# A change to a kernel

A Trainium2 kernel in raw Bass. Each change is traced through the code before it is run; then its result is given, and at the end why.

## The inputs

From the reference program:

~~~python
D_MODEL = 1024
BATCH = 1
SEQ = 256
DEPTH = 1
NSA_HEADS = 8
NSA_KV_GROUPS = 2
NSA_HEADS_PER_GROUP = NSA_HEADS // NSA_KV_GROUPS
NSA_HEAD_DIM = 64
CMP_BLOCK = 32
CMP_STRIDE = 16
CMP_RATIO = CMP_BLOCK // CMP_STRIDE
CMP_HIDDEN = 256
SLC_BLOCK = 64
SLC_TOPK = 16
WINDOW = 512
Q_BLOCK = 128
GLA_HEADS = 4
GLA_KEY_DIM = 64
GLA_VAL_DIM = 128
GLA_RANK = 16
GLA_TAU = 16.0
GLA_CHUNK = 64
MOE_GROUPS = 4
MOE_EXPERTS_PER_GROUP = 8
MOE_N_EXPERTS = MOE_GROUPS * MOE_EXPERTS_PER_GROUP
MOE_TOPK = 2
MOE_D_FF = 512
ROPE_THETA = 10000.0
EPS = 1e-6
NEG_INF = -1e30
FORCED_SCORE = 1e4
NSA_Q_W = NSA_HEADS * NSA_HEAD_DIM
NSA_KV_W = NSA_KV_GROUPS * NSA_HEAD_DIM
GLA_QK_W = GLA_HEADS * GLA_KEY_DIM
GLA_V_W = GLA_HEADS * GLA_VAL_DIM
IN_SPLITS = (NSA_Q_W,) + (NSA_KV_W,) * 6 + (3 * NSA_HEADS, GLA_QK_W, GLA_QK_W, GLA_V_W, GLA_RANK, GLA_V_W, D_MODEL, D_MODEL)
IN_WIDTH = sum(IN_SPLITS)
DEPTH_2 = 2
GRID_W = 64
CTX_LEN = 256
NORM_EPS = 1e-6
HEAD_DIM = 64
A_HEADS = 8
def setup_inputs(seed=0):
    out = dict(first_inputs(seed))
    for name, value in second_inputs(seed + 1).items():
        if name != "x":
            out[name + "_2"] = value
    return out
def setup_inputs(seed=0):
    import zlib
    import numpy as np
    out = dict(_drawn_inputs(seed))
    spreads = {}
    factors = {'cmp_pos_k': 8.0,
     'cmp_b1_k': 8.0,
     'cmp_b2_k': 8.0,
     'cmp_pos_v': 3.959,
     'cmp_b1_v': 8.0,
     'cmp_b2_v': 5.321,
     'gla_norm_g': 3.635,
     'b_grp': 3.368,
     'b_exp': 6.514,
     'g_final': 2.736,
     'ada_b_2': 7.038,
     'norm_g_2': 8.0,
     'a_sink_2': 8.0,
     'b_q_norm_g_2': 8.0,
     'b_w_uq_2': 4.258,
     'b_kv_norm_g_2': 8.0,
     'c_rpb_2': 8.0}
    for name, (base, spread) in spreads.items():
        noise = np.random.default_rng([zlib.crc32(name.encode()), seed]).standard_normal(out[name].shape)
        drawn = base * np.exp(spread * noise) if base else spread * noise
        out[name] = __import__('jax').numpy.asarray(drawn.astype(out[name].dtype))
    for name, factor in factors.items():
        out[name] = (out[name] * factor).astype(out[name].dtype)
    return out
~~~

## The kernel

This version passes the check below. Parts that the changes do not touch are left out, as marked.

~~~python
from collections import namedtuple
from contextlib import ExitStack
import numpy as np
import concourse.bass as bass
from concourse import mybir
from concourse.alu_op_type import AluOpType as ALU
F32 = mybir.dt.float32
F32R = mybir.dt.float32r
I32 = mybir.dt.int32
U32 = mybir.dt.uint32
ACT = mybir.ActivationFunctionType
X = mybir.AxisListType.X
# ... lines 13 to 15 left out
GROUP = 4
# ... lines 17 to 23 left out
CONST = [("ident", 128), ("nhalf", 16), ("inv", 32), ("desc", 8), ("iota", 64), ("pick", 2), ("minus", 1), ("sel", 120), ("bd", 8), ("fold", 30), ("causal", 256),
# ... lines 25 to 27 left out
Tile = namedtuple("Tile", "v src full n slot")
# ... lines 29 to 34 left out
def bc(ap, axis, n):
# ... lines 36 to 38 left out
    return a.to_broadcast(shape)
class Banks:
    def __init__(self, ps, full, evac):
        self.ps, self.full, self.evac = ps, full, evac
# ... lines 43 to 92 left out
def rows_at(v, n):
    if isinstance(v, tuple):
# ... lines 95 to 107 left out
class Weights:
    def __init__(self, views, sems, source, over):
        self.views, self.sems, self.source, self.over = views, sems, source, over
        self.ring, self.side = None, ""
        self.fours, self.context = None, None
        self.n = [0] * len(views)
        self.tiles, self.order, self.last, self.ahead_of, self.fresh = {}, [], {}, {}, {}
        self.done, self.ends = {}, {}
    def take(self, name):
        ring = self.fours if name[0] in "GUD" else self.context if self.context and name.startswith("ctx/") else self.ring
        key, src, i = (self.side, name), self.source[name.split("/")[-1]], ring.next()
        if isinstance(self.views[i], tuple):
            self.n[i] += 16 * len(self.views[i])
            v, s, at = [], [], 0
            for y in self.views[i]:
                x = y.shape[1] // src.shape[2]
                v.append(shaped(y, (src.shape[0], x, src.shape[2])))
                s.append(src[:, at:at + x, :])
                at += x
            self.tiles[key] = Tile(tuple(v), tuple(s), self.sems[i], self.n[i], i)
        else:
            self.n[i] += 16
            self.tiles[key] = Tile(shaped(self.views[i], src.shape), src, self.sems[i], self.n[i], i)
# ... lines 131 to 153 left out
def build(nc, d, out):
    with ExitStack() as ctx:
        sems = {}
        def sem(name):
            if name not in sems:
                sems[name] = ctx.enter_context(nc.semaphore(name))
            return sems[name]
        def sb(name, shape, dt=F32):
            return ctx.enter_context(nc.sbuf_tensor(name, shape, dt))
        ps = [ctx.enter_context(nc.psum_tensor(f"ps{i}", [128, 512], F32)) for i in range(8)]
# ... lines 164 to 184 left out
        class Region:
            def __init__(self, lo, hi):
                self.at, self.hi = lo, hi
            def __call__(self, name, shape, dt=F32):
# ... lines 189 to 191 left out
                with ExitStack() as s:
                    if self.at:
                        s.enter_context(nc.sbuf_tensor(f"under_{name}", [128, self.at], F32))
# ... lines 195 to 301 left out
        ident = C("ident")
# ... lines 303 to 319 left out
        source = {"sm": d["w_sm"]}
        def quarters(name, src):
            for c in range(4):
                source[f"{name}.{c}"] = src[:, 2 * c:2 * c + 2, :]
# ... lines 324 to 337 left out
        for c in range(4):
            if c < 2:
                source[f"kvc.{c}"] = d["w_kvc"][:, 4 * c:4 * c + 4, :]
            source[f"w1k.{c}"] = d["w1k"][:, 4 * c:4 * c + 4, :]
            source[f"w1v.{c}"] = d["w1v"][:, 4 * c:4 * c + 4, :]
            for x in range(2):
                source[f"bias{c}.{x}"] = d["bias"][c // 2][:, 4 * (c % 2) + 2 * x:4 * (c % 2) + 2 * x + 2, :]
        for l in range(2):
            for c in range(6):
                quarters(f"ada{l}{c}", d["w_ada"][l, c])
        for n, rows_ in (("nsa", "(k p) n -> p k n"), ("gla", "(p k) n -> p k n")):
            for c in range(2):
                for x in range(2):
                    source[f"p{n}{c}.{x}"] = d["w_proj_" + n].rearrange(rows_, k=4)[:, 2 * x:2 * x + 2, c * 512:c * 512 + 512]
        for k in range(3):
            source[f"uq.{k}"] = d["b_w_uq"].rearrange("(p k) n -> p k n", k=3)[:, k:k + 1, :]
        for k in range(2):
            source[f"ukv.{k}"] = d["b_w_ukv"].rearrange("(p k) n -> p k n", k=2)[:, k:k + 1, :]
        for x in range(32):
            y, a = x // GROUP, x % GROUP
# ... lines 358 to 364 stand in the diff
        lev0, amask0 = const_o["lev"][0], const_o["amask"][0]
        ring += [rt[:, :, :].rearrange("p a b -> p (a b)"), cst[:, lev0:lev0 + SLOT], cst[:, amask0:amask0 + SLOT]]
        EXTRA, EXTRA_FOUR = (28, 29, 30, 31), 32
        CONTEXT, FOURS, ONCE_FOURS = (12, 19, 20, 21), (EXTRA_FOUR, 13, 14, 15), (16, 17, 18, 33, 35)
        EARLY_FOURS = (17, 18)
        TWO_HALVES, GROW, PIECES = 33, 34, 35
        w_full = [sem(f"w{i}") for i in range(len(ring))]
        OTHER = {22 + x: 13 + x for x in range(6)}
        over = {13: (0, 1, 2, 3), 14: (4, 5, 6, 7), 15: (8, 9, 10, 11)}
        over.update({22 + x: (2 + x,) for x in range(6)})
        extra = [Region(EXTRA_AT + x * SLOT, EXTRA_AT + 4 * SLOT)(f"w_{EXTRA[x]}", [128, SLOT]) for x in range(4)]
        extra.append(Region(EXTRA_AT, EXTRA_AT + 4 * SLOT)(f"w_{EXTRA_FOUR}", [128, 4 * SLOT]))
        over[EXTRA_FOUR] = EXTRA
        extra.append((grow[:, :, :].rearrange("p i n -> p (i n)"), bSPT[:, 3:7, :].rearrange("p i n -> p (i n)")))
        extra.append(growc)
        extra.append((vT[:, 4:8, :].rearrange("p k t -> p (k t)"), junk, *(places_[:, i, 16:32, :].rearrange("p e j -> p (e j)") for i in range(2)),
                      ckc[:, :, :].rearrange("p i n -> p (i n)"), cqc[:, :, :].rearrange("p i n -> p (i n)")[:, 0:512]))
        W = Weights([x if isinstance(x, tuple) else x[:, :] for x in ring + ring[2:8] + extra], w_full + w_full[13:19] + [sem(f"w{x}") for x in (*EXTRA, EXTRA_FOUR, TWO_HALVES, GROW, PIECES)], source, over)
        W.ring = Ring(*EXTRA[1:], *range(10), EXTRA[0])
# ... lines 384 to 408 left out
        S1, S2 = Split("s1", ab0), Split("s2", ab1)
# ... lines 410 to 418 left out
        def rest_splits(e, who, sp, name, more=0):
            upto = min(sp.names.index(name) + 1 + more, len(sp.names))
            for j in range(sp.at.get(who, 0), upto):
                if sp.on_pool[j] == (who == "pool"):
                    w = W[sp.names[j]]
                    e.wait_ge(sp.whole, j + 1)
                    e.tensor_tensor(sp.b(j), w.v, sp.a(j).bitcast(F32), ALU.subtract).then_inc(sp.parts[j % NAB], 1)
                    W.release(sp.names[j], sp.parts[j % NAB], j // NAB + 1)
            sp.at[who] = max(upto, sp.at.get(who, 0))
# ... lines 428 to 477 left out
        def mm(e, out_, pairs, start=True, stop=True):
            for i, (l, r) in enumerate(pairs):
                ins = e.matmul(out_, l, r, start=start and i == 0, stop=stop and i == len(pairs) - 1)
            return ins
        def pe_to_T(e, name, cols, nk, ring_, *need):
            for s, v in need:
                e.wait_ge(s, v)
            for k0 in range(0, nk, 4):
                t = bank.take(ring_, name)
                free(e, t)
                for k in range(min(4, nk - k0)):
                    ins = e.transpose(t.ps[:, k * 128:k * 128 + 128], cols(k0 + k), ident)
# ... lines 490 to 497 left out
        def pe_norm(e, name, i, diag_, need, ring_):
            e.wait_ge(*need)
            rv = h[:, i, :].rearrange("p (d k) -> p k d", k=8)
            for k0 in (0, 4):
                t = bank.take(ring_, name)
                free(e, t)
                for k in range(4):
                    ins = e.matmul(t.ps[:, k * 128:(k + 1) * 128], rv[:, k0 + k, :], diag_, start=True, stop=True)
                ins.then_inc(t.full, 1)
        def dve_norm(e, name, n, a, b2=None):
            for k0 in (0, 4):
                t = bank[name][2 * n + k0 // 4]
# ... lines 510 to 514 left out
                e.tensor_tensor(x, blocks(t), bc(a[:, k0:k0 + 4], 2, 128), ALU.mult).then_inc(t.evac, 1)
                if b2 is not None:
                    e.wait_ge(t.evac, t.n)
                    e.tensor_tensor(x, x, bc(b2[:, k0:k0 + 4], 2, 128), ALU.add).then_inc(mixed, 1)
        def act_norm(e, name, n, i, A, shifted):
            for k0 in (0, 4):
                t = bank[name][2 * n + k0 // 4]
# ... lines 522 to 526 left out
                e.activation(A[:, k0:k0 + 4, i * 128:(i + 1) * 128], bT[:, (c - 1) % 3, :].rearrange("p (k t) -> p k t", k=4),
                             ACT.Copy).then_inc(upper, 1)
        def norm_part(e, c, i, A, B):
            k0 = 4 * ((c - 1) % 2)
            o = (slice(None), slice(k0, k0 + 4), slice(i * 128, (i + 1) * 128))
# ... lines 532 to 562 left out
        def pe_attend(e, at, ring_, need):
# ... lines 564 to 566 left out
            for step in range(at.n + 4):
# ... lines 568 to 577 left out
                if 0 <= i < at.n:
# ... lines 579 to 582 left out
                    for c in range(0, u["nk"], 128):
                        ins = e.transpose(t.ps[:, c:c + 128], at.P[:, i % 3, c:c + 128], ident)
# ... lines 585 to 588 left out
                if 0 <= i < at.n:
# ... lines 590 to 593 left out
                    mm(e, t.ps[:, 0:64], [(at.T[:, i % 3, j * 128:(j + 1) * 128], v) for j, v in enumerate(u["v"])]).then_inc(t.full, 1)
        def dve_attend(e, at, steps, bias_ready=None):
            for step in range(at.n + 4):
                yield
                i = step - 1 + at.soon
                if 0 <= i < at.n:
# ... lines 600 to 607 left out
                    elif u["mode"] == "biased":
# ... lines 609 to 621 left out
                    elif u["mode"] == "biased":
# ... lines 623 to 635 left out
        def act_attend(e, at):
            for step in range(at.n + 4):
                yield
                i = step - 1 + at.soon
                if 0 <= i < at.n:
# ... lines 641 to 649 left out
                    else:
                        src = at.S[:, i % 2, 0:nk] if u["mode"] == "masked" else t.ps[:, 0:nk]
                        ins = e.activation(p[:, 0:nk], src, ACT.Exp, bias=m[:, 1:2], scale=sc, accum_out=m[:, 2:3])
                        if u["mode"] == "plain":
                            ins.then_inc(t.evac, 1)
                        elif not at.sink:
# ... lines 656 to 708 left out
        def pe_idle(e, t, n, x):
            for _ in range(n):
                e.matmul(t.ps[:, 0:256], ident, x, start=True, stop=True)
# ... lines 712 to 717 left out
        def pe_pairs(e, at, need=(), idle=0):
# ... lines 719 to 721 left out
            for step in range(at.n + 2):
# ... lines 723 to 737 left out
                if 0 <= p < at.n:
                    turned[p] = []
                    for hp in range(2):
# ... lines 741 to 745 left out
                        for c in range(4):
                            ins = e.transpose(t.ps[:, c * 128:c * 128 + 128], bP[:, (2 * p + hp) % 3, c * 128:c * 128 + 128], ident)
# ... lines 748 to 751 left out
                if p >= 0:
# ... lines 753 to 755 left out
                    if not draining:
                        e.wait_ge(rec_wide, at.rec0 + p + 1)
                        e.transpose(t.ps[:, 128:256], rec_cols[p % 2][:, :], ident)
# ... lines 759 to 764 left out
                    if draining:
                        e.wait_ge(rec_wide, at.rec0 + p + 1)
                        ins = e.transpose(t.ps[:, 128:256], rec_cols[p % 2][:, :], ident)
# ... lines 768 to 799 left out
        def act_pairs(e, at, more=None):
            for step in range(at.n + 1):
                if step < at.n:
                    m = st[:, step % 4, :]
                    for hp in range(2):
# ... lines 805 to 810 left out
                        src = bS[:, hp, :] if at.masked else t.ps[:, :]
                        ins = e.activation(bP[:, u % 3, :], src, ACT.Exp, bias=m[:, hp:hp + 1], scale=-1.0, accum_out=m[:, 2 + hp:3 + hp])
# ... lines 813 to 827 left out
        def pool_pairs(e, at, before_=None):
            for step in range(at.n):
# ... lines 830 to 842 left out
                e.tensor_tensor(m[:, 4:6], m[:, 2:4], C("minus").to_broadcast([128, 2]), ALU.pow).then_inc(pair_rec, 1)
# ... lines 844 to 859 left out
        def pe_modulations(e, ring):
            for l in range(2):
                for c in range(6):
# ... lines 863 to 881 left out
                    for j in range(4):
                        ins = e.transpose(g.ps[:, j * 128:(j + 1) * 128], part[:, j * 128:(j + 1) * 128], ident)
# ... lines 884 to 923 left out
        def pool_decayed(e):
            for l, m in enumerate(STEPS):
                for j in range(2):
                    v = cum[:, j, :].rearrange("p (n a m) -> p n a m", a=2, m=m)
                    mid = v[:, :, 0, m - 1:m].to_broadcast([128, 128 // m, m])
# ... lines 929 to 961 left out
        def pe_decayed(e, ring):
# ... lines 963 to 995 left out
            for i in range(2):
                t = bank.take(ring, "gla_o")
                free(e, t)
                for hh in range(4):
# ... lines 1000 to 1003 left out
                    ins = mm(e, t.ps[:, v], pairs)
# ... lines 1005 to 1068 left out
        def pe_nsa(e, ring, last):
# ... lines 1070 to 1082 left out
            def turn(p):
                i = NSA_PAIRS[p][1]
                turned[p] = [bank.take(ring, "nsa_t") for _ in range(2)]
                for hp, t in enumerate(turned[p]):
                    free(e, t)
                    e.wait_ge(nsa_norm, 2 * p + hp + 1)
                    for c in range(0, 256 * (i + 1), 128):
                        ins = e.transpose(t.ps[:, c:c + 128], NSA_P[(2 * p + hp) % 4][:, c:c + 128], ident)
# ... lines 1091 to 1168 left out
        def pool_nsa(e):
            def roots(p):
# ... lines 1171 to 1173 left out
                G_.did(e.tensor_tensor(m[:, 0:4], m[:, 4:8], C("minus").to_broadcast([128, 4]), ALU.pow))
# ... lines 1175 to 1235 left out
        def pe_first(e):
# ... lines 1237 to 1243 left out
            j = S1.add("sm")
            a, b = S1.a(j), S1.b(j)
            t = bank.take(ALL, "sm")
# ... lines 1247 to 1262 left out
            for i in range(2):
                ins = e.matmul(t.ps[:, i * 128:(i + 1) * 128], rsx[:, i:i + 1].to_broadcast([128, 128]), ident, start=True, stop=True)
# ... lines 1265 to 1268 left out
            for i in range(2):
                ins = e.transpose(t.ps[:, i * 32:i * 32 + 24], gateT[32:56, i * 128:(i + 1) * 128], ident[32:56, 32:56])
# ... lines 1271 to 1295 left out
            e.wait_ge(*emptied("sm"))
# ... lines 1297 to 1332 left out
            for m in range(2):
# ... lines 1334 to 1338 left out
                for g in range(2):
                    ins = mm(e, t.ps[0:15, g * 64:g * 64 + 64], [(hid[:, m, c, 15 * g:15 * g + 15], w2[:, c, :]) for c in range(2)])
# ... lines 1341 to 1346 left out
            for g in range(2):
                ins = e.transpose(t.ps[:, g * 16:g * 16 + 15], kcr[0:15, g, :, :].rearrange("p a r -> p (a r)"), ident[0:15, 0:15])
# ... lines 1349 to 1367 left out
            for i in range(2):
# ... lines 1369 to 1371 left out
                e.transpose(t.ps[0:120, 0:128], rt[:, i, 0:120], ident).then_inc(t.full, 1)
# ... lines 1373 to 1426 left out
        def act_upper(e, name, i, A, n0):
            for k0 in (0, 4):
                t = bank[name][n0 + k0 // 4]
                e.wait_ge(t.full, t.n)
                e.activation(A[:, k0:k0 + 4, i * 128:(i + 1) * 128], blocks(t), ACT.Copy).then_inc(upper_out, 1)
        upper_out = sem("upper_out")
        n_upper = Count()
        def dve_lower(e, name, i, A, B, n0):
            for k0 in (0, 4):
                t = bank[name][n0 + k0 // 4]
                o = (slice(None), slice(k0, k0 + 4), slice(i * 128, (i + 1) * 128))
                e.wait_ge(upper_out, n_upper.up())
                e.tensor_tensor(B[o], blocks(t), A[o].bitcast(F32), ALU.subtract).then_inc(t.evac, 1)
        def act_first(e):
            e.wait_ge(load_x, 32)
            A_.did(e.activation(junk, h[:, 0, :], ACT.Square, scale=1.0 / 32.0, accum_out=ss[:, 0:1]))
            act_splits(e, S1, "sm")
# ... lines 1444 to 1447 left out
            act_splits(e, S1, "sm", 2)
            t = bank["sm"][0]
# ... lines 1450 to 1523 left out
        def dve_lin(e, sp, name, outs=(), more=3):
            rest_splits(e, "dve", sp, f"{name}.3", more)
# ... lines 1526 to 1537 left out
            e.tensor_tensor(dst1, a, b, ALU.subtract)
            ins = e.tensor_tensor(dst2, c, f, ALU.add)
            if done is None:
                V_.did(ins)
            else:
                ins.then_inc(done, 1)
        def own_half(e, dst, which, i, name, n=4):
            t = bank[name][i]
            e.wait_ge(t.full, t.n)
            for hp in range(2):
                o = slice(64 * hp, 64 * hp + 64)
                ins = e.tensor_copy(dst[o, hp, which, i * 128:(i + 1) * 128], blocks(t, n)[o])
            ins.then_inc(t.evac, 1)
        def chain(ins):
            V_.did(ins)
            V_.after()
        def dve_first(e):
# ... lines 1555 to 1562 stand in the diff
            dve_lin(e, S1, "gqk")
            t = bank["rsrow"][0]
            e.wait_ge(t.full, t.n)
            e.tensor_copy(rsrow[:, :], t.ps[:, 0:256]).then_inc(t.evac, 1)
            e.wait_ge(t.evac, t.n)
            t = bank["sm"][0]
            e.wait_ge(act_made, GATE_COPIED)
            e.tensor_tensor(alow[:, :], t.ps[0:16, 0:256], rsrow[0:16, :], ALU.mult).then_inc(t.evac, 1)
            for j, t in enumerate(bank["gqk"]):
                e.wait_ge(t.full, t.n)
                e.scalar_tensor_tensor(out=qk[:, j, :], in0=t.ps[:, 0:256], scalar=0.125 if j < 2 else 1.0, in1=rsrow[:, :],
                                       op0=ALU.mult, op1=ALU.mult).then_inc(t.evac, 1)
            e.wait_ge(load1, 48)
            chain(e.tensor_copy(posf[:, :], post[:, :]))
            chain(e.tensor_tensor(ang[:, :, :], bc(C("inv"), 1, 3), bc(posf[:, :], 2, 32), ALU.mult))
            twopi = 2.0 * np.pi
            hi = float(np.float32(np.round(twopi * 128) / 128))
# ... lines 1580 to 1596 left out
            rest_splits(e, "dve", S1, "kvc.1", 3)
            e.wait_ge(cleared, YN_ZERO)
            for m, t in enumerate(bank["kvc"]):
# ... lines 1600 to 1606 left out
                for g in range(2):
                    for jp in range(2):
                        p0 = 64 * jp
                        src = bS[p0:p0 + 64, g ^ jp, 0:256].rearrange("p (n s) -> p s n", s=16)
                        for half in range(2):
                            ins = e.tensor_tensor(Bt[p0:p0 + 64, m, 8 * half:8 * half + 8, 15 * g:15 * g + 15], src[:, jp:16:2, half:half + 15],
                                                  bc(pos[p0:p0 + 64, 8 * half:8 * half + 8], 2, 15), ALU.add)
                if m == 0:
                    V_.did(ins)
                    rest_splits(e, "dve", S1, "gr.3")
# ... lines 1617 to 1632 left out
            for i in range(2):
                rest_splits(e, "dve", S1, f"m10.{i}")
# ... lines 1635 to 1653 left out
            rest_splits(e, "dve", S1, "m01.0")
# ... lines 1655 to 1664 left out
            rest_splits(e, "dve", S1, "m01.1")
# ... lines 1666 to 1669 left out
            rest_splits(e, "dve", S1, "m01.2")
# ... lines 1671 to 1678 left out
            rest_splits(e, "dve", S1, "m01.3")
# ... lines 1680 to 1710 left out
            rest_splits(e, "dve", S1, "m11.2")
            for c in range(2):
                sm = grows if c == 0 else xsm
# ... lines 1714 to 1716 left out
                for i in range(2):
# ... lines 1718 to 1724 left out
                    e.tensor_tensor(o, t.ps[:, :], sm[:, i, 0, :], ALU.mult).then_inc(t.evac, 1)
                    if c == 1 and i == 0:
                        rest_splits(e, "dve", S1, "out0.1")
                        dve_context_norm(e)
                        rest_splits(e, "dve", S1, "out0.2")
# ... lines 1730 to 1732 left out
                    e.tensor_tensor(bS[:, 0, :], g.ps[:, :], sm[:, i, 1, :], ALU.mult).then_inc(g.evac, 1)
# ... lines 1734 to 1743 left out
        def pool_first(e):
# ... lines 1745 to 1762 left out
            rest_splits(e, "pool", S1, "m10.3")
            e.wait_ge(*use("krT"))
            e.memset(Am[:, :, :, :], 0.0).then_inc(cleared, 1)
            for i in range(2):
                e.wait_ge(c_sum, i + 1)
                G_.did(e.tensor_tensor(st[:, 2 + i, :], st[:, 2 + i, :], C("minus").to_broadcast([128, 8]), ALU.pow))
                G_.after()
                if i == 0:
                    e.wait_ge(*emptied("sm"))
# ... lines 1772 to 1778 left out
        cscaled, kd_ready, cnsink = sem("clow_scaled"), sem("ckd_ready"), sem("cnsink")
        crows, cka_zero = sem("crows"), sem("cka_zero")
        cadded, cdiag = sem("cadded"), sem("cdiag")
        half_used = sem("half_used")
        halves = Count()
        rowsc = cqc[:, :, :].rearrange("p i n -> p (i n)")[:, 0:768].rearrange("p (i h r) -> p i h r", i=2, h=4)
        kdc = cS[:, 0, :].rearrange("p (g a r) -> p g a r", g=2, a=2)
        scratch = ZOc[:, 0, 0:512]
        cjunk = ZOc[:, 1, :]
        gfin_row = Uc[:, 0:4, :].rearrange("p k t -> p (k t)")
        Uc2 = xs[:, :, :].rearrange("p i n -> p (i n)").rearrange("p (k t) -> p k t", k=8)
        def diagc(i):
            return cT[:, 0, i * 128:(i + 1) * 128]
        def used_up(name, ins):
            ins.then_inc(half_used, 1)
            W.release(name, half_used, halves.up())
        def pe_row_bcast(e, name, col, ring):
            for k0 in (0, 4):
# ... lines 1797 to 1803 stand in the diff
            return [dv[:, k0:k0 + 4, :] for k0 in (0, 4)]
        def act_rows(e, name, dst, n=0):
            for t, o in zip(bank[name][n:n + 2], row_places(dst)):
                e.wait_ge(t.full, t.n)
                e.activation(o, blocks(t), ACT.Copy).then_inc(t.evac, 1)
        def pe_last_quarter(e, name, cols, U=Uc):
            w = W[f"ctx/{name}.3"]
            e.wait_ge(w.full, w.n)
            for i, t in enumerate(bank["ctx/" + name]):
                for k in range(2):
                    ins = e.matmul(t.ps[:, 0:cols], U[:, 6 + k, i * 128:(i + 1) * 128], w.v[:, k, 0:cols], start=False, stop=k == 1)
                ins.then_inc(t.full, 1)
        def pe_plain_lin(e, name, cols, U=Uc, ring=FOUR, put_off=False):
            use_ = [bank.take(ring, "ctx/" + name) for _ in range(2)]
            for c in range(4):
                w = W[f"ctx/{name}.{c}"]
                if c == 3 and put_off:
                    W.release(f"ctx/{name}.3", use_[1].full, use_[1].n)
# ... lines 1822 to 1859 left out
        def pe_context_heads(e, name, need):
            for x in range(2):
# ... lines 1862 to 1865 left out
                for y in range(2):
                    for i in range(2):
                        ins = e.transpose(t.ps[0:96, y * 256 + i * 128:y * 256 + (i + 1) * 128], rowsc[:, i, 2 * x + y, :], ident)
# ... lines 1869 to 2062 left out
        def dve_context(e, gathered):
# ... lines 2064 to 2134 left out
            for i in range(2):
                e.tensor_scalar(diagc(i), ident, frs[:, i:i + 1], None, ALU.mult).then_inc(cdiag, 1)
# ... lines 2137 to 2207 left out
        GROUPS = 32 // GROUP
# ... lines 2209 to 2216 left out
        def pe_route(e, steps):
# ... lines 2218 to 2220 left out
            for i in range(2):
# ... lines 2222 to 2225 left out
                mm(e, t.ps[:, 0:128], [(vT[:, k, i * 128:(i + 1) * 128], wr[k]) for k in range(8)]).then_inc(t.full, 1)
# ... lines 2227 to 2230 left out
            mm(e, t.ps[:, 0:32], [(C("before"), A[:, 0, :])])
            mm(e, t.ps[:, 32:64], [(C("ones"), A[:, 0, :]), (C("before"), A[:, 1, :])])
            mm(e, t.ps[:, 64:96], [(C("ones"), A[:, 0, :]), (C("ones"), A[:, 1, :])]).then_inc(t.full, 1)
# ... lines 2234 to 2248 left out
        def dve_route(e, steps):
            for i in range(2):
                for k0 in (0, 4):
                    t = bank["vT"][2 * i + k0 // 4]
                    e.wait_ge(t.full, t.n)
                    e.tensor_tensor(vT[:, k0:k0 + 4, i * 128:(i + 1) * 128], blocks(t), bc(S("gffn")[:, k0:k0 + 4], 2, 128),
# ... lines 2255 to 2268 left out
            def first_max(oh, x, top, n):
                chain(e.tensor_tensor(oh, x, top.to_broadcast([128, 2, n]), ALU.is_equal))
                chain(e.tensor_tensor(oh, oh, bc(C("desc")[:, 8 - n:8], 1, 2), ALU.mult))
                chain(e.tensor_reduce(dn[:, :, 0], oh, X, ALU.max))
                chain(e.tensor_tensor(oh, oh, dn.to_broadcast([128, 2, n]), ALU.is_equal))
            chain(e.tensor_reduce(m1[:, :, 0], g4, X, ALU.max))
            e.tensor_tensor(eg, g4, m1.to_broadcast([128, 2, 4]), ALU.subtract).then_inc(lowered, 1)
# ... lines 2276 to 2300 left out
            chain(e.tensor_tensor(oh8, oh8, c1.to_broadcast([128, 2, 8]), ALU.mult))
            chain(e.tensor_tensor(oh8b, oh8b, c2.to_broadcast([128, 2, 8]), ALU.mult))
            chain(e.tensor_tensor(oh8, oh8, oh8b, ALU.add))
            cv = comb[:, :, :].rearrange("p i (g e) -> p i g e", g=4)
            e.tensor_tensor(cv[:, 0], bc(oh8[:, 0], 1, 4), bc(oh4[:, 0], 2, 8), ALU.mult)
            e.tensor_tensor(cv[:, 1], bc(oh8[:, 1], 1, 4), bc(oh4[:, 1], 2, 8), ALU.mult).then_inc(routing, 1)
            t = bank["count"][0]
            e.wait_ge(t.full, t.n)
            e.wait_ge(routing, ONEHOT)
            V_.did(e.tensor_reduce(cnt[:, :], t.ps[:, 64:96], X, ALU.max))
            e.scalar_tensor_tensor(out=key[:, :, :], in0=t.ps[:, 0:64].rearrange("p (i e) -> p i e", i=2), scalar=1.0, in1=A,
                                   op0=ALU.add, op1=ALU.mult).then_inc(t.evac, 1)
            V_.after()
            e.tensor_copy(flag[:, :], cnt[0:1, :]).then_inc(routing, 1)
            e.wait_ge(t.evac, t.n)
            dve_places(e, 0)
            some(steps, 4)
        def dve_places(e, x):
            for i in range(2):
                ins = e.tensor_tensor(places_[:, i, x:x + 8, :], bc(C("iota")[:, 0:CAP], 1, 8), bc(key[:, i, x:x + 8], 2, CAP), ALU.is_equal)
# ... lines 2321 to 2326 stand in the diff
            if at <= CTX_LAST:
                return CTX_NORM2 * (at - CTX_FROM) / (CTX_LAST - CTX_FROM)
            return CTX_NORM2 + (CTX_WORK - CTX_NORM2) * (at - CTX_LAST) / (CTX_POINTS - CTX_LAST)
        def pe_sparse(e, steps):
            pace = Pace(steps)
            def gather(p, parts=(0, 4)):
                for k0 in parts:
                    t = sbank.take(MOE, "gather")
                    free(e, t)
                    e.wait_ge(placed, p * GROUP // 8 + 1)
                    e.wait_ge(scaled_h, 2)
                    for k in range(4):
                        ins = mm(e, t.ps[:, k * 128:(k + 1) * 128],
                                 [(xs[:, i, (k0 + k) * 128:(k0 + k + 1) * 128],
                                   places_[:, i, GROUP * p:GROUP * p + GROUP, :].rearrange("p e j -> p (e j)")) for i in range(2)])
                    ins.then_inc(t.full, 1)
            def up(p, n):
# ... lines 2344 to 2363 left out
            def put_back(p):
                for x in sbank["weights"][p:p + 1] + sbank["y"][2 * p:2 * p + 2]:
                    e.wait_ge(x.evac, x.n)
                if p == GROUPS - 1:
# ... lines 2368 to 2371 left out
                for i in range(2):
                    for c in range(2):
                        if p < GROUPS - 1:
                            t = sbank.take(MOE, "put")
                            free(e, t)
                            to, done = t.ps, t.full
                        else:
                            to, done = ps[2 * i + c], summed
                        e.matmul(to[:, :], sw[:, p % 2, i * 128:(i + 1) * 128], yk[:, p % 2, c * 512:c * 512 + 512],
                                 start=True, stop=True).then_inc(done, 1)
            def weights(p):
                t = sbank.take(MOE, "weights")
                free(e, t)
                e.wait_ge(weighed, p + 1)
                for i in range(2):
                    ins = e.transpose(t.ps[:, i * 128:(i + 1) * 128], gwt[:, p % 2, i].rearrange("p e j -> p (e j)"), ident)
                ins.then_inc(t.full, 1)
            def down(p):
                x = sbank["turn"][p]
                e.wait_ge(x.evac, x.n)
# ... lines 2392 to 2407 stand in the diff
                        ins.then_inc(down_used, 1)
                        W.release(f"D{p}.{f}", down_used, 3 * p + f + 1)
                    else:
                        W.release(f"D{p}.{f}", t.full, t.n)
                    if p + f == 0:
                        pe_last_quarter(e, "cq", 416)
                    pace.go()
            def pe_idle_last(e, n):
                b = MOE.banks[MOE.at % len(MOE.banks)]
                t = Use(ps[b], sbank.full[b], sbank.evac[b], sbank.n[b] + 1)
                free(e, t)
                pe_idle(e, t, n, LEV)
            def turn(p):
                t, x = sbank.take(MOE, "turn"), sbank["u"][p]
                free(e, t)
                e.wait_ge(x.evac, x.n)
                for f in range(4):
                    ins = e.transpose(t.ps[:, f * 128:(f + 1) * 128], hp_[p % 2][:, f * 128:(f + 1) * 128], ident)
                ins.then_inc(t.full, 1)
            gather(0)
            for p in range(GROUPS):
# ... lines 2429 to 2433 left out
                if p < GROUPS - 1:
                    gather(p + 1, (0,))
                turn(p)
                if p < GROUPS - 1:
# ... lines 2438 to 2440 left out
            put_back(GROUPS - 1)
        def act_sparse(e, steps):
            pace = Pace(steps)
            for p in range(GROUPS):
# ... lines 2445 to 2472 left out
        def dve_sparse(e, steps):
            pace = Pace(steps)
            def gathered(p):
                for k0 in (0, 4):
                    t = sbank["gather"][2 * p + k0 // 4]
# ... lines 2478 to 2481 left out
                    e.tensor_tensor(ve[:, p % 2, k0:k0 + 4, :], t.ps[:, :].rearrange("p (k j) -> p k j", k=4),
                                    bc(S("gffn")[:, k0:k0 + 4], 2, 128), ALU.mult).then_inc(t.evac, 1)
# ... lines 2484 to 2495 left out
            for p in range(GROUPS):
# ... lines 2497 to 2518 left out
                if p < GROUPS - 1:
# ... lines 2520 to 2523 left out
        def pool_sparse(e, steps):
            pace = Pace(steps)
            e.wait_ge(routing, COMBINED)
            for p in range(GROUPS):
# ... lines 2528 to 2542 left out
        dhT = places_[:, :, :, :].rearrange("p i e j -> p (i e j)").rearrange("p (a f t) -> p a f t", a=2, f=4)
        def pe_dense(e, steps):
            def up(x):
# ... lines 2546 to 2550 left out
                e.matmul(t.ps[:, 0:256], ident[0:32, x:x + 1].to_broadcast([32, 128]), combT, start=True, stop=True).then_inc(t.full, 1)
                for c in range(4):
                    for n in "gu":
                        W[f"{n}{x}.{c}"]
                for f in range(4):
                    t = dbank.take(DENSE, "f")
                    free(e, t)
                    for n, o in (("g", 0), ("u", 256)):
                        for k in range(8):
                            w = W[f"{n}{x}.{k // 2}"]
                            if f == 0 and k % 2 == 0:
                                e.wait_ge(w.full, w.n)
                            ins = e.matmul(t.ps[:, o:o + 256], w.v[:, k % 2, f * 128:(f + 1) * 128], vT[:, k, :], start=k == 0, stop=k == 7)
                    ins.then_inc(t.full, 1)
                for c in range(4):
                    for n in "gu":
                        W.release(f"{n}{x}.{c}", t.full, t.n)
            def down(x):
                e.wait_ge(d_h, 4 * x + 4)
                for f in range(4):
                    w = W[f"d{x}.{f}"]
# ... lines 2572 to 2578 stand in the diff
                if x < 31:
                    ins.then_inc(d_down, 1)
                for f in range(4):
                    W.release(f"d{x}.{f}", *((d_down, x + 1) if x < 31 else (summed, 4)))
            for k in ahead:
                if W.tiles[k].slot in (*ONCE_FOURS, GROW):
                    e.wait_ge(W.tiles[k].full, W.tiles[k].n)
            pe_last_quarter(e, "cq", 416)
            e.wait_ge(scaled_h, 2)
            for i in range(2):
                for k0 in (0, 4):
                    t = dbank.take(DENSE, "rows")
                    free(e, t)
                    for k in range(4):
                        ins = e.transpose(t.ps[:, k * 128:(k + 1) * 128], turned_rows(i)[:, k0 + k, :], ident)
                    ins.then_inc(t.full, 1)
            for t in dbank["rows"]:
# ... lines 2596 to 2601 left out
            for i in range(2):
                ins = e.transpose(t.ps[0:32, i * 128:(i + 1) * 128], comb[:, i, :], ident)
# ... lines 2604 to 2625 left out
        def dve_dense(e, steps):
            for n, t in enumerate(dbank["rows"]):
                i, k0 = n // 2, n % 2 * 4
                e.wait_ge(t.full, t.n)
                e.tensor_tensor(vT[:, k0:k0 + 4, i * 128:(i + 1) * 128], blocks(t), bc(S("gffn")[:, k0:k0 + 4], 2, 128),
                                ALU.mult).then_inc(t.evac, 1)
            Pace(steps).rest()
            for x in range(32):
# ... lines 2634 to 2637 left out
                for f in range(4):
                    t, o = dbank["f"][4 * x + f], dhT[:, x % 2, f, :]
# ... lines 2640 to 2676 left out
        def pe_heads(e, name, x, ready, ring_=None):
# ... lines 2678 to 2680 left out
            for y in range(2):
                for i in range(2):
                    ins = e.transpose(t.ps[0:96, y * 256 + i * 128:y * 256 + (i + 1) * 128], rows[:, i, 2 * x + y, :], ident)
# ... lines 2684 to 2800 left out
        last_half, last_sq = sem("last_half"), sem("last_sq")
        def act_last_squares(e, c):
            for i in range(2):
                o = slice(c * 512, c * 512 + 512)
                if c == 0:
                    e.wait_ge(last_half, i + 1)
# ... lines 2807 to 2890 left out
        def dve_residual(e, name, c, n0):
            for i in range(2):
                t, o = bank[name][i], h[:, i, c * 512:c * 512 + 512]
                V_.after()
                if n0 == 2 and 0 < 2 * c + i < 3:
                    e.wait_ge(last_half, 2 * c + i)
# ... lines 2897 to 2904 left out
                elif n0 == 2:
                    ins.then_inc(last_half, 1)
# ... lines 2907 to 2915 left out
        def dve_second(e):
# ... lines 2917 to 2934 left out
            rest_splits(e, "dve", S2, "qa.2")
# ... lines 2936 to 2943 left out
            rest_splits(e, "dve", S2, "kva.2")
# ... lines 2945 to 2948 left out
            for i in range(2):
                v = qa[:, i, :].rearrange("p (h r a) -> p h r a", h=8, a=2)
                rope_pairs(e, v[:, :, :, 0], v[:, :, :, 1], i, "cosa", "sina", 8, 32)
                rest_splits(e, "dve", S2, ("cq.0", "cq.2")[i])
# ... lines 2953 to 2958 left out
            for i in range(2):
# ... lines 2960 to 2965 left out
                if i == 0:
                    rest_splits(e, "dve", S2, "za.0")
# ... lines 2968 to 2971 left out
            rest_splits(e, "dve", S2, "za.2")
# ... lines 2973 to 3002 left out
            def lower_zb(step):
                if step in (3, 5):
                    rest_splits(e, "dve", S2, f"zb.{step - 3}")
# ... lines 3006 to 3017 left out
            def lower_bo(step):
                if step in (2, 4):
                    rest_splits(e, "dve", S2, f"bo0.{step - 2}")
# ... lines 3021 to 3045 left out
            for c in range(2):
                dve_lin(e, S2, f"co{c}")
                dve_residual(e, f"co{c}", c, 2)
                if c == 0:
                    all_emptied(e, "grown1")
                    e.wait_ge(last_half, 2)
# ... lines 3052 to 3060 left out
        def pool_second(e):
# ... lines 3062 to 3064 left out
            rest_splits(e, "pool", S2, "qa.2")
            for i in range(2):
                pool_norm(e, i, UA, UB)
            rest_splits(e, "pool", S2, "za.1")
# ... lines 3069 to 3071 left out
            rest_splits(e, "pool", S2, "za.3")
            def lower_zb1(step):
                if step == 2:
                    rest_splits(e, "pool", S2, "zb.1")
            pool_pairs(e, WIN, lower_zb1)
            rest_splits(e, "pool", S2, "zb.3")
            def lower_bo1(step):
                if step == 3:
                    rest_splits(e, "pool", S2, "bo0.1")
# ... lines 3081 to 3084 left out
            rest_splits(e, "pool", S2, "bo1.3")
# ... lines 3086 to 3111 left out
                e.wait_ge(last_sq, 3 + i)
                G_.did(e.tensor_scalar(ss[:, i:i + 1], ss[:, i:i + 1], ss[:, 2 + i:3 + i], EPS, ALU.add, ALU.add))
                G_.after()
                e.tensor_tensor(rs[:, i:i + 1], ss[:, i:i + 1], nhalf[:, 0:1], ALU.pow).then_inc(rooted, 1)
        def fetch(e, k):
            side, name = k
            w = W.tiles[k]
            for q in W.ahead_of[k]:
                e.wait_ge(*(W.done.get((side, q[1])) or W.done["", q[1]]))
            if w.slot in EARLY_FOURS:
                e.wait_ge(*use("ogT"))
            elif w.slot in (*CONTEXT, GROW) and W.fresh[k]:
                e.wait_ge(*W.done["", "pgla1.1"])
            elif w.slot == TWO_HALVES:
                e.wait_ge(*use("mxT"))
            elif w.slot == PIECES:
                e.wait_ge(*use("router"))
# ... lines 3129 to 3135 stand in the diff
                e.dma_start(w.v, w.src).then_inc(w.full, 16)
        def sp_first(e):
            e.dma_start(cst[:, 0:first_n], d["const"][:, 0:first_n]).then_inc(load_x, 16)
            e.dma_start(h[:, 0:2, :], d["x"].rearrange("o (t p) d -> p (o t) d", p=128)).then_inc(load_x, 16)
            e.dma_start(sml[:, 0:first_s], d["small"][:, 0:first_s]).then_inc(load0, 16)
            e.dma_start(post[:, :], d["pos"]).then_inc(load0, 16)
            for k in W.order[0:9]:
                fetch(e, k)
            e.dma_start(cst[:, first_n:amask0], d["const"][:, first_n:amask0]).then_inc(load1, 16)
            e.dma_start(sml[:, first_s:], d["small"][:, first_s:]).then_inc(load1, 16)
            e.dma_start(h[:, 2:4, :], d["ctx"].rearrange("o (t p) d -> p (o t) d", p=128)).then_inc(load1, 16)
            soon = [k for k in ahead if W.tiles[k].slot in EARLY_FOURS]
            for k in W.order[9:n_first]:
                if k[1] == "pgla1.0":
                    for q in soon:
                        fetch(e, q)
                fetch(e, k)
            by_slot = {W.tiles[k].slot: k for k in ahead}
            for x in (*FOURS[0:2], TWO_HALVES, FOURS[2], 16, PIECES, FOURS[3], GROW):
                fetch(e, by_slot[x])
        def sp_experts(e, side):
# ... lines 3157 to 3159 left out
            for k in second[0:8]:
# ... lines 3161 to 3163 left out
                e.dma_start(w.v, w.src).then_inc(w.full, 16)
# ... lines 3165 to 3218 left out
        def _(e):
# ... lines 3220 to 3223 left out
            W.fours = Fours(FOURS, (*FOURS[0:3], PIECES, 17, 18, 16, TWO_HALVES, FOURS[3]))
# ... lines 3225 to 3258 left out
def constants():
    f = np.float32
    p = np.arange(128)
    o = {"ident": np.eye(128)}
# ... lines 3263 to 3280 left out
    for name, d in (("a", 64), ("b", 32)):
        n = d // 4
        inv = (f(10000.0) ** (-np.arange(n, dtype=f) / f(n))).astype(f)
        row, col = (tok // 64).astype(f), (tok % 64).astype(f)
        ang = np.concatenate([row[..., None] * inv, col[..., None] * inv], -1).astype(f)
# ... lines 3286 to 3299 left out
    return np.concatenate([np.asarray(o[n], f).reshape(128, w) for n, w in CONST], 1)
def tiles(w, k, *cols):
    w = w.reshape(128, k, w.shape[1])
    return np.ascontiguousarray(np.concatenate([w[:, :, c] for c in cols], 2))
def kernel(**inputs):
# ... lines 3305 to 3311 left out
    col = [slice(c[i], c[i + 1]) for i in range(15)]
    ab = a["ab_in_w_2"][0]
    cin = a["c_in_w_2"][0]
    def kmaj(v, k):
        return v.reshape(128, k)
    def tmaj(v, k):
        return v.reshape(k, 128).T
    def rep(v):
        return np.broadcast_to(v.reshape(1, -1), (128, v.size))
    def pairs(pos):
        return pos.reshape(16, 128).T
    def half(s, n):
        return slice(s.start + n * 64, s.start + n * 64 + 64)
    wr = np.concatenate([a["w_grp"][0], a["w_exp"][0]], 1).reshape(128, 288)
    wa2 = np.zeros((128, 256), f)
    wa2[0:16] = a["gla_w_a2"][0]
    small = {
# ... lines 3329 to 3333 left out
        "cc": np.stack([kmaj(a["c_2"][0], 8), kmaj(a["c_ctx_2"], 8)], 2).reshape(128, 16),
        "adab": a["ada_b_2"].reshape(2, 3, 128, 8).transpose(2, 0, 1, 3).reshape(128, 48),
        "posk": pairs(a["cmp_pos_k"][0]), "posv": pairs(a["cmp_pos_v"][0]),
        "w2k": a["cmp_w2_k"][0].reshape(2, 128, 64).transpose(1, 0, 2).reshape(128, 128),
        "w2v": a["cmp_w2_v"][0].reshape(2, 128, 64).transpose(1, 0, 2).reshape(128, 128),
# ... lines 3339 to 3347 left out
    bias = a["c_rpb_2"][0][:, dr, dc].reshape(2, 8, 2, 128, 256).transpose(0, 3, 1, 2, 4).reshape(2, 128, 8, 512)
    def pos_tile(w):
        return np.ascontiguousarray(w.reshape(16, 128, 256).transpose(1, 0, 2))
    def by_fours(w):
        return w.reshape(8, 4, 128, 4, 2, 512).transpose(0, 3, 2, 1, 4, 5).reshape(8, 4, 128, 8, 512)
    ada = a["ada_w_2"].reshape(2, 128, 8, 3, 128, 8).transpose(0, 3, 5, 1, 2, 4)
    ada = ada.reshape(2, 6, 4, 128, 8, 128).transpose(0, 1, 3, 4, 2, 5).reshape(2, 6, 128, 8, 512)
    send = {
        "const": constants(),
        "small": np.concatenate([np.asarray(small[n]).reshape(128, w) for n, w in SMALL], 1),
        "pos": np.stack([pos[0:128], pos[128:256], pos[ends]], 1),
        "x": a["x"], "ctx": a["ctx_2"],
        "w_gqk": tiles(w_in, 8, col[8], col[9]), "w_sm": tiles(np.concatenate([w_in, np.zeros((1024, 16), f)], 1), 8, col[11], slice(c[15], c[15] + 16), col[7]),
        "w_gv": tiles(w_in, 8, col[10]), "w_q": tiles(w_in, 8, col[0]),
        "w_kv": tiles(w_in, 8, col[3], col[5], col[4], col[6]),
        "w_kvc": tiles(w_in, 8, *[half(col[m], g) for m in (1, 2) for g in range(2)]),
        "w1k": pos_tile(a["cmp_w1_k"][0]), "w1v": pos_tile(a["cmp_w1_v"][0]),
        "w_gr": tiles(w_in, 8, col[12]),
# ... lines 3366 to 3372 stand in the diff
        "w_za": tiles(ab, 8, slice(768, 1280)), "w_zb": tiles(ab, 8, slice(1952, 2464)),
        "w_cq": tiles(ab, 8, slice(1280, 1664), slice(1920, 1952)),
        "b_w_uq": a["b_w_uq_2"][0], "b_w_ukv": a["b_w_ukv_2"][0], "ab_out_w": a["ab_out_w_2"][0],
        "w_c": np.stack([tiles(cin, 8, slice(512 * j, 512 * j + 512)) for j in range(8)]),
        "bias": np.ascontiguousarray(bias), "c_out_w": a["c_out_w_2"][0],
    }
    nc = _bacc.Bacc("TRN2", target_bir_lowering=False, num_devices=1, dynamic_dma_scratch_size=64)
    arrays, d = {}, {}
    for name, v in send.items():
        v = np.ascontiguousarray(v)
        arrays[f"in_{name}"] = v
        d[name] = nc.dram_tensor(f"in_{name}", v.shape, _mybir.dt.from_np(v.dtype), kind="ExternalInput").ap()
    out = nc.dram_tensor("out_0", (1, 256, 1024), _mybir.dt.float32, kind="ExternalOutput").ap()
    build(nc, d, out)
    r = _run(nc, [arrays], core_ids=[0])
    return r.results[0]["out_0"]
~~~

## The check

Each version is built for the chip and then run in the instruction-level simulator with its race detector on. The run must end, and the outputs must be finite and agree with the reference within bounds. A version can fail by a data race, a semaphore race, a deadlock, NaN or inf, wrong values, a read of memory that it has not written, or a refusal by the build. The simulator fills memory that was never written with NaN and refuses most reads of bytes that still belong to an earlier tile. The race detector takes semaphore waits and drains, with what follows from them, as order. Queue order serves between TensorE's matmuls and transposes, except in the row-tile case below; on another engine it does not order a compute instruction's write after an earlier compute instruction's read, whatever the distance. It also counts as data races, when nothing orders them, two engines on one PSUM bank and 32-partition quadrant, reads included; two matmuls from different row tiles of one tiling mode into one bank and quadrant; and two Pool instructions in which different Q7 cores both read or both write the same 16 partitions, the cores being counted from each operand's start partition. A wait on an engine's compute instruction covers its earlier compute instructions. Most reads of SBUF or PSUM bytes last written under another tensor's name are refused, padding included.

## Change 1, to the kernel above

~~~diff
--- before.py
+++ after.py
@@ -358,7 +358,7 @@
             for c in range(4):
                 source[f"g{x}.{c}"] = d["w_gate"][y, c][:, 2 * a:2 * a + 2, :]
                 source[f"u{x}.{c}"] = d["w_up"][y, c][:, 2 * a:2 * a + 2, :]
-                source[f"d{x}.{c}"] = d["w_down"][y, c][:, a:a + 1, :]
+                source[f"d{x}.{c}"] = d["w_down"][y, c].rearrange("p (h b) (t n) -> p h (b t) n", h=2, t=2)[:, :, a, :]
         for y in range(32 // GROUP):
             for c in range(4):
                 source[f"G{y}.{c}"], source[f"U{y}.{c}"], source[f"D{y}.{c}"] = (d["w_" + n][y, c] for n in ("gate", "up", "down"))
@@ -1555,8 +1555,8 @@
             e.memset(bP[:, 0, :], 0.0).then_inc(dve_made, 1)
             e.wait_ge(load0, 32)
             dve_norm(e, "norm0", 0, S("gmix"))
+            rest_splits(e, "dve", S1, "sm")
             dve_norm(e, "norm0", 1, S("gmix"))
-            rest_splits(e, "dve", S1, "sm")
             norm_part(e, 3, 1, uA, uB)
             norm_part(e, 4, 1, uA, uB)
             rest_splits(e, "dve", S1, "sm", 2)
@@ -1797,7 +1797,7 @@
                 t = bank.take(ring, name)
                 free(e, t)
                 for k in range(4):
-                    ins = e.matmul(t.ps[:, k * 128:(k + 1) * 128], col(k0 + k).to_broadcast([128, 128]), ident, start=True, stop=True)
+                    ins = e.transpose(t.ps[:, k * 128:(k + 1) * 128], col(k0 + k).to_broadcast([128, 128]), ident)
                 ins.then_inc(t.full, 1)
         def row_places(dst):
             dv = dst.rearrange("p (n k) -> p k n", k=8)
@@ -2321,6 +2321,8 @@
             ins.then_inc(placed, 1)
         sbank = Banks(ps, [None] * 4 + [sem(f"moe_full{i}") for i in range(4)], [None] * 4 + [sem(f"moe_evac{i}") for i in range(4)])
         up_used, down_used = sem("up_used"), sem("down_used")
+        LAST_DOWN = f"D{GROUPS - 1}.3"
+        last_half, LAST_HALF = W.sems[TWO_HALVES], 16 * len(W.views[TWO_HALVES]) + 16
         weighed = sem("weighed")
         CTX_WORK, CTX_POINTS, CTX_FROM, CTX_LAST, CTX_NORM2 = 1901, 94, 8, 81, 1552
         def ctx_target(at):
@@ -2392,16 +2394,19 @@
                 use_ = [sbank.take(MOE, "y") for _ in range(2)]
                 for f in range(4):
                     w = W[f"D{p}.{f}"]
-                    if p == GROUPS - 1 and f > 0:
-                        pe_idle_last(e, 5)
+                    if p == GROUPS - 1 and f == 2:
+                        pe_idle_last(e, 4)
                     e.wait_ge(w.full, w.n)
                     for c, t in enumerate(use_):
                         if f == 0:
                             free(e, t)
+                        if f"D{p}.{f}" == LAST_DOWN and c == 1:
+                            pe_idle_last(e, 2)
+                            e.wait_ge(last_half, LAST_HALF)
                         for a in range(GROUP):
                             o = slice(CAP * a, CAP * a + CAP)
                             ins = e.matmul(t.ps[o, :], hT[:, p % 2, f * 128 + CAP * a:f * 128 + CAP * a + CAP],
-                                           w.v[:, a, c * 512:c * 512 + 512], start=f == 0, stop=f == 3)
+                                           w.v[:, 2 * c + a // 2, a % 2 * 512:a % 2 * 512 + 512], start=f == 0, stop=f == 3)
                         if f == 3:
                             ins.then_inc(t.full, 1)
                     if f < 3:
@@ -2572,7 +2577,7 @@
                     e.wait_ge(w.full, w.n)
                 for i in range(2):
                     for c in range(2):
-                        ins = mm(e, ps[2 * i + c][:, :], [(dhT[:, x % 2, f, i * 128:(i + 1) * 128], W[f"d{x}.{f}"].v[:, 0, c * 512:c * 512 + 512])
+                        ins = mm(e, ps[2 * i + c][:, :], [(dhT[:, x % 2, f, i * 128:(i + 1) * 128], W[f"d{x}.{f}"].v[:, c, :])
                                                           for f in range(4)], start=x == 0, stop=x == 31)
                         if x == 31:
                             ins.then_inc(summed, 1)
@@ -3129,7 +3134,10 @@
                 e.wait_ge(scaled_h, 2)
             elif [x for x in W.fresh[k] if x >= 10 and x not in EXTRA]:
                 e.wait_ge(*use("out1"))
-            if isinstance(w.v, tuple):
+            if name == LAST_DOWN:
+                e.dma_start(w.v[:, 0:2, :], w.src[:, 0:2, :]).then_inc(w.full, 16)
+                e.dma_start(w.v[:, 2:4, :], w.src[:, 2:4, :]).then_inc(last_half, 16)
+            elif isinstance(w.v, tuple):
                 for v, src in zip(w.v, w.src):
                     e.dma_start(v, src).then_inc(w.full, 16)
             else:
@@ -3366,7 +3374,7 @@
         "w_m": np.stack([tiles(w_in, 8, slice(c[13] + 512 * j, c[13] + 512 * j + 512)) for j in range(4)]),
         "w_proj_nsa": a["w_proj_nsa"][0], "w_proj_gla": a["w_proj_gla"][0], "w_out": a["w_out"][0],
         "w_gate": by_fours(a["w_gate"][0]), "w_up": by_fours(a["w_up"][0]),
-        "w_down": a["w_down"][0].reshape(8, 4, 4, 128, 1024).transpose(0, 2, 3, 1, 4),
+        "w_down": a["w_down"][0].reshape(8, 4, 4, 128, 2, 512).transpose(0, 2, 3, 4, 1, 5).reshape(8, 4, 128, 4, 1024),
         "w_ada": np.ascontiguousarray(ada),
         "w_qa": tiles(ab, 8, slice(0, 512)),
         "w_kva": tiles(ab, 8, slice(512, 768), slice(1664, 1920)),
~~~

### Trace

**Step 1. The hunks in order.**
- `source["d{x}.{c}"]`: a new view of `w_down[y, c]`, shape [128, 2, 512] instead of [128, 1, 1024].
- `dve_first`: `rest_splits(e, "dve", S1, "sm")` moves ahead of the second `dve_norm`. It touches `sp.whole`, `sp.parts` and the split buffers.
- `pe_row_bcast`: a matmul with `ident` becomes a transpose, into the same PSUM columns.
- New assignments in `build`: `LAST_DOWN`, `last_half`, `LAST_HALF`.
- Sparse `down`: idle matmuls moved, a new wait on `last_half`, and a new index into `w.v`.
- Dense `down`: index `v[:, c, :]`.
- `fetch`: `D7.3` goes out as two DMAs, the second incrementing `last_half`.
- Host: `w_down` is permuted.

**Step 2. Host layout and the sparse read.** The array is reshaped to (y, a, f, p, c, n) = (8, 4, 4, 128, 2, 512). It is transposed to (y, f, p, c, a, n) and reshaped to (8, 4, 128, 4, 1024). The 512-wide block with index 4c + a lies at row 2c + a//2, half a%2. The sparse read takes `w.v[:, 2 * c + a // 2, a % 2 * 512:...]`. First, c=0, a=0: row 0, columns 0:512. Middle, c=0, a=3: row 1, columns 512:1024. Last, c=1, a=3: row 3, columns 512:1024. All agree. The c=0 reads use rows 0 and 1, which is exactly the first DMA `w.v[:, 0:2, :]`. The c=1 reads use rows 2 and 3, the second DMA.

**Step 3. The dense read.** Does the view give the same block? In `"p (h b) (t n) -> p h (b t) n"`, b steps 1024 elements and t steps 512, so (b t) merges into one dimension of 4 with step 512. At fixed a the view is h=c, b=a//2, t=a%2, which is block 4c + a. The slot still holds 2·512 = 1024 elements, the shape that `g{x}.{c}` already has. `v[:, c, :]` is [128, 512], a full bank for the matmul. The values are the same as before.

**Step 4. The moved split on DVE.** `rest_splits` waits for `sp.whole >= j + 1`, which `act_splits(e, S1, "sm")` supplies. In `act_first` that call stands right after the wait on `load_x` and one Square. Could ACT be waiting there for the second DVE norm? The printed lines before that call show no such wait. The body of `act_splits` is left out, so its buffer waits cannot be read; these are the earliest splits. No cycle appears in the printed lines.

**Step 5. The transpose in `pe_row_bcast`.** Per the Trainium skill's TensorE page, a transpose computes `in.T @ identity`. With `in` the column broadcast to [128, 128], the result has the column's values along every row, as the matmul gave. Input and output are fp32, so the rule about transposes with 1- or 2-byte elements does not apply. Nothing accumulates in these columns, and `t.full` is incremented as before.

**Step 6. The indices behind the new semaphore line.** `EXTRA` is 28..31, so `ring` has 22 views and six follow at 22..27. `W.sems[33]` is then the semaphore made for TWO_HALVES. `W.views[33]` is the pair `(grow..., bSPT...)`, length 2. So `LAST_HALF` = 16·2 + 16 = 48. The intent is that the slot's single use (`ONCE_FOURS` contains 33) leaves the semaphore at 32 and the second half of `D7.3` lifts it to 48. With that semaphore the arithmetic would be sound.

**Step 7. Which object does `last_half` name when it is used?** The new line sits in `build`, inside the `with`, at eight spaces. Further down, at the same indentation in the same function, stands `last_half, last_sq = sem("last_half"), sem("last_sq")`. The two assignments share one local variable. `down` inside `pe_sparse`, and `fetch`, read it as a closure variable, at the time they are called and not when they are defined. The engine bodies (`def _(e):`) that drive them come near line 3218, after the rebinding, and `fetch` itself is defined after it. So both `.then_inc(last_half, 16)` and `e.wait_ge(last_half, LAST_HALF)` act on the semaphore named "last_half". `LAST_HALF` was computed once and stays 48.

**Step 8. Values on that semaphore.** SP issues the second DMA of `D7.3`: the semaphore goes from 0 to 16. The other printed increments are in `dve_residual` under `n0 == 2`, reached by `dve_residual(e, f"co{c}", c, 2)` in `dve_second`. They come in single units, for c = 0 and i in 0..1, so two in all. Total at best 16 + 2 = 18, below 48. The 32 from the TWO_HALVES fetch goes to `w.full` of slot 33, a different semaphore.

**Step 9. The PE side.** At p = 7, f = 3: `e.wait_ge(w.full, w.n)` passes on the first half's 16. The c=0 matmuls are issued. At c == 1 `pe_idle_last(e, 2)` runs, then PE waits for 48 and finds 16. PE never issues the four c=1 matmuls, so `use_[1].full` is not incremented, and `put_back(7)` and `summed` are not reached. The residual increments on DVE belong to the second block, which needs the MoE result, so even they do not arrive. PE stops for good.

**Step 10. Does the run reach this path?** The choice follows `flag`, copied from `cnt`, the largest expert load. The lines with the branch are left out, so the taken side cannot be read. Two choices for each of 256 tokens over 32 experts average 16 per expert, and `iota` against `CAP` gives 32 places (16·CAP must equal 512 in the PIECES view). The sparse side is the likely one. On the dense side nothing touches `last_half` early, and step 3 found it right.

**Step 11. Remaining places.** `pe_idle_last` writes the next bank in the MOE ring after `free`, which is not one of the two in `use_`. `D7.3` must be a plain view: `w.v[:, 0:2, :]` needs that, as the former `w.v[:, a, ...]` did. A second harm of the rebinding is that `e.wait_ge(last_half, i + 1)` in `act_last_squares` would be met early by the DMA's 16. That lies after the halt, so it is not met first.

**Step 12. Weighing.** The layout, the views and the transpose close. The rebinding of `last_half` leaves a wait for 48 on a semaphore that reaches 16, on every schedule of the sparse path. The semaphore mix-up in the last residual ranks behind it, since execution does not get there. The forecast is a hang on TensorE in the last expert group's down projection; the only way round it is a run that takes the dense side.

Verdict before the run: it deadlocks (chance of passing: 6 in 100).

### Result

The version deadlocked.

~~~text
DeadlockException: Deadlock detected!
simulate(): machine quiescent with 37 timeline(s) still parked — deadlock:
  core 0 I-11045: parked on SemWait { wait: SyncWait { sync_type: semaphore, id: 229, ant_name: Some("moe_full3"), wait_mode: sem_ge_imm, wait_value: Some(23), wait_reg: None }, receive_overhead_ns: 4 }
  core 0 I-14646: parked on SemWait { wait: SyncWait { sync_type: semaphore, id: 223, ant_name: Some("summed"), wait_mode: sem_ge_imm, wait_value: Some(1), wait_reg: None }, receive_overhead_ns: 7 }
  core 0 I-15912: parked on SemWait { wait: SyncWait { sync_type: semaphore, id: 252, ant_name: Some("mean_ready"), wait_mode: sem_ge_imm, wait_value: Some(1), wait_reg: None }, receive_overhead_ns: 35 }
[cut]
~~~

## Trying a fix

Steps 7 to 9 found this fault: the later `last_half` assignment rebinds the name, so PE waits for 48 on a semaphore at 16. The parked waits on `moe_full3` for 23 and `summed` for 1 fit PE stopping before the second half of `D7.3`. The message is cut.

~~~diff
--- before.py
+++ after.py
@@ -2323,5 +2323,5 @@
         up_used, down_used = sem("up_used"), sem("down_used")
         LAST_DOWN = f"D{GROUPS - 1}.3"
-        last_half, LAST_HALF = W.sems[TWO_HALVES], 16 * len(W.views[TWO_HALVES]) + 16
+        down_half, DOWN_HALF = W.sems[TWO_HALVES], 16 * len(W.views[TWO_HALVES]) + 16
         weighed = sem("weighed")
         CTX_WORK, CTX_POINTS, CTX_FROM, CTX_LAST, CTX_NORM2 = 1901, 94, 8, 81, 1552
@@ -2403,5 +2403,5 @@
                         if f"D{p}.{f}" == LAST_DOWN and c == 1:
                             pe_idle_last(e, 2)
-                            e.wait_ge(last_half, LAST_HALF)
+                            e.wait_ge(down_half, DOWN_HALF)
                         for a in range(GROUP):
                             o = slice(CAP * a, CAP * a + CAP)
@@ -3137,5 +3137,5 @@
             if name == LAST_DOWN:
                 e.dma_start(w.v[:, 0:2, :], w.src[:, 0:2, :]).then_inc(w.full, 16)
-                e.dma_start(w.v[:, 2:4, :], w.src[:, 2:4, :]).then_inc(last_half, 16)
+                e.dma_start(w.v[:, 2:4, :], w.src[:, 2:4, :]).then_inc(down_half, 16)
             elif isinstance(w.v, tuple):
                 for v, src in zip(w.v, w.src):
~~~

With a name of its own, the half keeps the semaphore of slot 33: 32 from that slot's two DMAs, then 48 after the second half, which is what PE awaits. The residual semaphore again counts only its own units. The remaining risks are another use of slot 33 or a wait on its 32 that is ordered badly against the new increment, and a fault in the moved split or the transpose that the halt hid. These weigh modestly. Chance of passing: 85 in 100.

The patched version passed the check.

The run confirms that the renamed pair ends the deadlock and that the moved split, the transpose and the new `w_down` layout pass beside it; no run tested those hunks alone, and the patched version was not run on a chip. The branch on `flag` is left out, so the pass does not show that the dense read of the new layout was run; for that read step 3 stands alone. The patch cures the fault: the c == 1 reads wait for the DMA of their rows through slot 33's semaphore, at 48. That slot 33 is filled only once is read from the name `ONCE_FOURS`; the pass agrees with it. The patch keeps every part of the change.

## Why change 1 failed

The rule is Python's late binding: nested functions read a shared local of `build` when they are called, so the later assignment decides. Before the change `last_half` was bound once, and `D7.3` came in one DMA counted on `w.full`. A chip would hang too (not run): the unreachable count is in the program, and the Trainium skill's hang page names unsatisfiable semaphore waits as a cause.

The trace in hindsight. Steps 7 to 9 decided it, and their counts hold. Step 4 rested on the left-out body of `act_splits`, step 10 on the unseen branch and on an average load, which does not bound the largest one, and step 11 on the unprinted MOE ring. The message names a semaphore of the sparse path's banks, which fits step 10, and the pass of the patched version settles, for this check, the doubts on the moved split, the transpose and the layout as the sparse path reads it. The second harm in step 11, `act_last_squares` met early by the DMA's 16, is absent from the patched version, since its DMA no longer raises "last_half".

To carry over. When a change adds a local name in a long builder function whose nested functions run later, search the whole function for another assignment to that name, then count the increments on the semaphore it holds at call time against the wait.
